# A change to a kernel

A Trainium2 kernel in raw Bass. Each change is traced through the code before it is run; then its result is given, and at the end why.

## The inputs

From the reference program:

~~~python
D_MODEL = 1024
BATCH = 1
SEQ = 256
DEPTH = 1
HEAD_DIM = 64
SWA_HEADS = 8
SWA_KV_HEADS = 2
SWA_WINDOW = 128
SWA_BLOCK = 128
RNN_WIDTH = D_MODEL
RNN_BLOCKS = 16
RNN_BLOCK_WIDTH = RNN_WIDTH // RNN_BLOCKS
RNN_CONV = 4
RGLRU_C = 8.0
MOBA_HEADS = 8
MOBA_BLOCK = 256
MOBA_TOPK = 3
NUM_BUCKETS = 32
MAX_DISTANCE = 2048
D_FF = 2816
FFN_CONV = 3
RMS_EPS = 1e-6
NEG_INF = -1e30
N_BRANCH = 3
SWA_Q = SWA_HEADS * HEAD_DIM
SWA_KV = SWA_KV_HEADS * HEAD_DIM
MOBA_W = MOBA_HEADS * HEAD_DIM
IN_WIDTHS = (SWA_Q, SWA_KV, SWA_KV, RNN_WIDTH, RNN_WIDTH, MOBA_W, MOBA_W, MOBA_W, N_BRANCH * D_MODEL)
IN_OFFSETS = tuple(sum(IN_WIDTHS[:i + 1]) for i in range(len(IN_WIDTHS) - 1))
D_IN = sum(IN_WIDTHS)
D_MIX = SWA_Q + RNN_WIDTH + MOBA_W
DEPTH_2 = 2
MEM_LEN = 256
CONV_D = D_MODEL
CONV_K = 31
N_HEADS = 8
V_DIM = 2 * HEAD_DIM
QK_D = N_HEADS * 2 * HEAD_DIM
ATTN_D = N_HEADS * V_DIM
Q_BLOCK = 128
N_BUCKETS = 32
MAX_DISTANCE_2 = 128
POOL_WINDOWS = (2, 4, 8, 16)
X_HEADS = 4
def setup_inputs(seed=0):
    out = dict(first_inputs(seed))
    for name, value in second_inputs(seed + 1).items():
        if name != "x":
            out[name + "_2"] = value
    return out
def setup_inputs(seed=0):
    import zlib
    import numpy as np
    out = dict(_drawn_inputs(seed))
    spreads = {}
    factors = {'norm_mix': 5.022,
     'norm_ffn': 2.702,
     'qnorm_a': 8.0,
     'knorm_a': 8.0,
     'sinks': 8.0,
     'rnn_conv_b': 7.56,
     'rnn_gate_a_b': 8.0,
     'rnn_gate_x_b': 8.0,
     'qnorm_c': 8.0,
     'knorm_c': 8.0,
     'ffn_conv_b': 6.599,
     'conv_dw_b_2': 2.894,
     'conv_ln_b_2': 6.385,
     'attn_lam_2': 5.036}
    for name, (base, spread) in spreads.items():
        noise = np.random.default_rng([zlib.crc32(name.encode()), seed]).standard_normal(out[name].shape)
        drawn = base * np.exp(spread * noise) if base else spread * noise
        out[name] = __import__('jax').numpy.asarray(drawn.astype(out[name].dtype))
    for name, factor in factors.items():
        out[name] = (out[name] * factor).astype(out[name].dtype)
    return out
~~~

## The kernel

This version passes the check below. Parts that the changes do not touch are left out, as marked.

~~~python
import math
from contextlib import ExitStack
import concourse.bass as bass
from concourse import mybir
F32 = mybir.dt.float32
F32R = mybir.dt.float32r
ALU = mybir.AluOpType
ACT = mybir.ActivationFunctionType
AX_X = mybir.AxisListType.X
P = 128
T = 256
TT = T // P
D = 1024
NF = D // P
DFF = 2816
HD = 64
LINE = 384
# ... lines 18 to 20 left out
CONV_K = 31
RNN_K = 4
FFN_K = 3
LAYERS = 2
UNIT_KT = 4
COLS = 256
RAW = 6
# ... lines 28 to 32 left out
W_IN_1 = dict(qa=(0, 512), ka=(512, 128), va=(640, 128), xr=(768, 1024), yr=(1792, 1024), qc=(2816, 512),
              kc=(3328, 512), vc=(3840, 512), g=(4352, 3072))
# ... lines 35 to 40 left out
        at = 0
# ... lines 42 to 60 left out
def plan(stop=None):
    S = []
# ... lines 63 to 71 left out
    def add(kind, **k):
        S.append((kind, k))
    def gemm(w, col, kts, x, evac, ft0=0, form="F", cols=COLS, side=(), src=None, **k):
# ... lines 75 to 78 left out
        for j in range(n):
            nk = min(per, kts - j * per)
            u = dict(k, n=len(units), w=w, col=col, kt0=j * per, nkt=nk, x=x, ft0=ft0, form=form, cols=cols,
                     pair=p["id"], first=j == 0, last=j == n - 1, src=src)
# ... lines 83 to 100 left out
        for kind, k in S:
# ... lines 102 to 104 left out
        for kind, k in S:
# ... lines 106 to 108 left out
        for kind, k in S:
# ... lines 110 to 117 left out
    def split(buf, gen, src, fts=NF, ft0=0, **k):
# ... lines 119 to 187 left out
        if cfg in ("swa", "moba"):
# ... lines 189 to 206 left out
    def done(tag):
        return stop == tag
    def residual(key, form, **k):
        xv[0] += 1
        pending.append(dict(key=key, form=form, v=xv[0], **k))
# ... lines 212 to 230 left out
    for n in range(3, NF):
        first, second, sums = mod_vector(n, initial, 2 * n)
# ... lines 233 to 237 left out
    add("turn_x")
# ... lines 239 to 241 left out
    add("log_exp")
    add("x_rstd")
# ... lines 244 to 249 stand in the diff
    add("adapt", key="b1h", rstd="b1x", shift=0, scale=1, norm="norm_mix", after=None, v=0)
    def z1(name, j, evac, form="F", cols=COLS, **k):
        gemm("w_in", W_IN_1[name][0] + j * COLS, NF, ("H", "b1h"), evac, form=form, cols=cols, **k)
    waiting, normed = [], []
    def qk_units(name, n, dst, gain):
# ... lines 255 to 314 left out
    def mod_slots(chunks):
        slots, behind = [], []
        for n in chunks:
            s = new_stat()
            first, second, sums = mod_vector(n, s, 0)
# ... lines 320 to 322 left out
    add("hankel", which=0, l=0, after=None)
    xy, swa_in, moba_in = collect(inputs_xy), collect(inputs_swa), collect(inputs_moba)
    moba_in = spread(moba_in, attention("swa", 4))
    moba_in.append(("hankel", dict(which=1, l=0, after=("scores", "swa", 3))))
    xr_units = 1 + max(i for i, (kind, _) in enumerate(xy) if kind == "evac_xr")
# ... lines 328 to 333 stand in the diff
    first = len(moba) * 3 // 7
    rest = xy[xr_units:] + swa_in + moba_in + spread(oa, moba[:first])
    rest = spread(rest, rnn_slots())
    rest += spread(collect(merge_b), moba[first:])
    def merge_c():
        split("G", "oc", "qc", fts=4, ft0=4)
# ... lines 340 to 381 left out
                add("gain", key=key, l=l, row=(1, 7)[i], tile="f2", after=("unit", units[-1]["n"]))
# ... lines 383 to 390 left out
    def mixer(l):
# ... lines 392 to 405 left out
        def queries_pool():
            after = readers.get("G")
# ... lines 408 to 441 left out
        add("gain", key=key, l=l, row=3, tile="m", after=("turned", f"diff{l}", 7, 0))
# ... lines 443 to 451 left out
        for c in range(4):
            start = len(S)
            gemm("w_out_2", c * COLS, NF, ("H", key + "o"), "evac_ytok", form="T", c=c, yk=key, l=l)
            if c in (1, 2):
                first = next(i for i in range(start, len(S)) if S[i][0] == "unit")
# ... lines 457 to 476 left out
        add("gain", key=key, l=l, row=5, tile="c", after=("unit", readers["M"]))
# ... lines 478 to 507 left out
def build(nc, a, out, scratch, marks, final, stop=None):
    steps, splits, raws, stat_before = plan(stop)
    ctx = ExitStack()
    sb = lambda name, shape, dt=F32: ctx.enter_context(nc.sbuf_tensor(name, shape, dt))
    RAWB = sb("raw_weights", [P, RAW, UNIT_KT, COLS])
# ... lines 513 to 516 left out
    RX, RY, RQ = sb("rstd_x", [P, T]), sb("rstd_y", [P, T]), sb("rstd_q", [P, 2, T])
    RT = sb("rstd_tok", [P, TT])
    ASQ = sb("small_squares", [P, 2, 2, T])
    CT = sb("param_cols", [P, NCOLS])
    HALFB = sb("half_gate_bias", [P, 2 * NF])
# ... lines 522 to 528 stand in the diff
    RYT = sb("rstd_y_tok", [P, TT])
    NM, DEN, RD, ES = sb("neg_max", [P, 4]), sb("den", [P, 4]), sb("rden", [P, 4]), sb("sink_exp", [P, 4])
    HH, HL = sb("h_hi", [P, NF, T], F32R), sb("h_lo", [P, NF, T], F32R)
    def overlay(**shapes):
        with ExitStack() as c:
            return {n: c.enter_context(nc.sbuf_tensor(n, *(s if isinstance(s, tuple) else (s,)), F32)
                                       if not isinstance(s, tuple) else nc.sbuf_tensor(n, s[0], s[1]))
# ... lines 536 to 545 stand in the diff
                   fe1=[P, 2, T], hf1=[P, 2, 2, T])
# ... lines 547 to 559 stand in the diff
    ROWS = ASQ[:, 0].rearrange("p a t -> p (a t)")[:, 0:T].rearrange("p (b q) -> p b q", b=TT)
    GAIN = {"f2": o_f2["gain_f"][:], "m": o_m["k"][:, 0:4, :].rearrange("p f t -> p (f t)"), "c": o_c["gain_c"][:]}
    RT8 = sb("adapt_gain", [P, NF])
    MGS = {"b1": SQ[:], "m": o_m["pu"][:]}
    last_x = max(k["v"] for kind, k in steps if kind == "update_x")
    GP = ctx.enter_context(nc.psum_tensor("gemm_ps", [P, 2, 2, 512], F32))
    PB = ctx.enter_context(nc.psum_tensor("misc_ps", [P, 4, 512], F32))
    GPF = GP[:].rearrange("p a b c -> p (a b c)")
    PBF = PB[:].rearrange("p a b -> p (a b)")
    STAT = PB[:, 3, :]
# ... lines 570 to 576 stand in the diff
        "pe_setup", "pool_setup"]
    sems = {n: ctx.enter_context(nc.semaphore(n)) for n in names}
    count = {}
    def up(name, reached=None, by=1):
        count[name] = count.get(name, 0) + by
        if reached is not None:
            marks[reached] = (name, count[name])
        return count[name]
    def mark(reached, name):
        marks[reached] = (name, count[name])
    def at(*reached):
        assert reached in marks or not final, reached
        return marks.get(reached, (None, 1))[1]
    def done(reached):
        assert reached in marks or not final, reached
        name, value = marks.get(reached, (names[0], 1))
        return sems[name], value
# ... lines 594 to 600 left out
    BUF = {"x": X, "y": Y, "qa": o_b1["qa"], "ka": o_b1["ka"], "qc": o_b1["qc"], "kc": o_b1["kc"], "va": o_b1["va"],
# ... lines 602 to 610 left out
    def unit_of(buf, i, u):
        if u["cols"] <= COLS:
# ... lines 613 to 618 stand in the diff
            kt = i // 2 if cfg == "swa" else i
            vcol = (lambda m: (i // 2) * HD) if cfg == "swa" else (lambda m: (2 * i + m) * HD)
# ... lines 621 to 634 stand in the diff
                    v=[[v[:, b, (2 * i + f) * P:(2 * i + f + 1) * P] for b in (0, 1)] for f in (0, 1)],
                    hank=None, E=o_c["e3"], PT=o_c["pt3"], o=q[:, 2 * i:2 * i + 2, :], causal=False, pack="cross",
                    hname=None)
    def scores_at(c, qt, m, nk):
        return PB[:, qt, 0:nk] if c["maps"] == 1 else PB[:, m, P * qt:P * qt + nk]
# ... lines 640 to 645 left out
    def ready_of(k):
        src, f, gen = k["src"], k["f"], k["gen"]
# ... lines 648 to 666 left out
    def _(sp):
# ... lines 668 to 670 left out
        src = {"norm_mix": a["norm_mix"], "norm_ffn": a["norm_ffn"], "b_mod": a["b_mod"],
               "rnn_conv_w": a["rnn_conv_w"], "rnn_conv_b": a["rnn_conv_b"], "gate_a_b": a["rnn_gate_a_b"],
               "gate_x_b": a["rnn_gate_x_b"], "lambda": a["rnn_lambda"], "ffn_conv_w": a["ffn_conv_w"],
               "ffn_conv_b": a["ffn_conv_b"]}
# ... lines 675 to 679 left out
        def load_rows(tiles, sem, mark):
            for i in tiles:
                for name, at_, n in ROW_TILES[i][1]:
# ... lines 683 to 689 left out
                    first = used.get(name, 0)
                    used[name] = first + n
                    flat = bass.AP(tensor=ap.tensor, offset=ap.offset + first * P, ap=[[P, n], [1, P]])
                    sp.dma_start(o_set["rows"][at_:at_ + n, i, :], flat).then_inc(sems[sem], 16)
                    up(sem, mark, by=16)
        for u in raws:
            r = u["raw"]
            if r == RAW:
                sp.dma_start(IDENT[:], a["ident"]).then_inc(sems["ident_in"], 16)
                up("ident_in", ("ident",), by=16)
# ... lines 700 to 707 stand in the diff
                load_rows(range(1, len(ROW_TILES)), "rows_in2", ("rows2",))
            if r >= RAW:
                sp.wait_ge(*done(("free", r - RAW)))
            w = W_DRAM[u["w"]](u).rearrange("(k p) n -> p k n", p=P)
            if u["src"] == "mod":
                sp.dma_start(mod_raw(r), w[:, :, u["col"]:u["col"] + P]).then_inc(sems[f"raw_landed{r % RAW}"], 16)
# ... lines 714 to 716 left out
            dst = RAWB[:, r % RAW, 0:u["nkt"], :] if u["src"] == "dup" else unit_of(RAWB, r % RAW, u)
            sem = f"raw_landed{r % RAW}"
# ... lines 719 to 729 left out
            sp.dma_start(out[0].rearrange("(t p) d -> p t d", p=P)[:, :, s], XT[:, :, s]).then_inc(sems["y_out"], 16)
            up("y_out", by=16)
        sp.wait_ge(sems["y_out"], count["y_out"])
    @block.tensor
    def _(pe):
# ... lines 735 to 742 left out
                pe.wait_ge(sems["vec_split"], at("split", "H", k["key"], f - 4))
# ... lines 744 to 775 left out
        def pe_unit(u):
# ... lines 777 to 783 left out
                    pe.wait_ge(sems["vec_setup"], at("x", 0, 3))
            ps = GP[:, u["pair"] % 2, :, :]
# ... lines 786 to 816 left out
        def pe_window(k):
            ps, u, g = STAT.rearrange("p (a t) -> p a t", a=2), BUF["pt"], k["g"]
            stat_free(k["s"])
            pe.wait_ge(*done(("tm", "pt", k["l"], g * COLS)))
            pe.wait_ge(sems["windows_in"], at("win", k["l"]))
# ... lines 822 to 827 left out
        def pe_params(k):
            if k["part"] == 0:
                pe.wait_ge(sems["ident_in"], at("ident"))
# ... lines 831 to 837 stand in the diff
            t.then_inc(sems["pe_setup"], 1)
            up("pe_setup", ("rows_T", k["part"]))
        def pe_turn_x(k):
            pe.wait_ge(sems["x_in"], at("xtok"))
# ... lines 842 to 851 left out
            pe.wait_ge(sems["vec_setup"], at("cc"))
# ... lines 853 to 861 left out
            pe.wait_ge(sems["vec_mod"], at("mod_partial", k["turn"]))
# ... lines 863 to 869 left out
            pe.wait_ge(sems["bias_in"], at("bias_in"))
            pe.wait_ge(sems["vec_setup"], at("relb"))
            pe.wait_ge(sems["act_norm"], at("rstd", "b1x"))
            pe.wait_ge(sems["act_setup"], at("cols", 0))
# ... lines 874 to 881 left out
            pe.wait_ge(sems["vec_setup"], at("ones"))
# ... lines 883 to 888 left out
            pe.wait_ge(sems["vec_setup"], at("ones"))
# ... lines 890 to 902 left out
        def pe_qk_norm(k):
            stat_free(k["s"])
            pe.wait_ge(sems["act_drain"], at("asq", k["dst"], k["ft"]))
            pe.wait_ge(sems["consts_in"], at("consts"))
            mm = pe.matmul(STAT[:, :], HEADS[:], ASQ[:, k["b"]].rearrange("p a t -> p (a t)"), start=True, stop=True)
            mm.then_inc(sems["pe_norm"], 1)
            up("pe_norm", ("stat", k["s"]))
        def pe_scores(k):
            c = att(k["cfg"], k["i"])
# ... lines 912 to 921 stand in the diff
            elif k["cfg"][:4] == "diff":
                pe.wait_ge(sems["vec_drain"], at("fm", "q", int(k["cfg"][-1]), k["i"] // 2 * 2))
# ... lines 924 to 926 left out
            for qt in range(2):
                nk = P * (qt + 1) if c["causal"] else T
                for m in range(c["maps"]):
                    ps = scores_at(c, qt, m, nk)
                    if c["pack"] == "cross":
                        for f in (0, 1):
# ... lines 933 to 940 stand in the diff
            c, m = att(k["cfg"], k["i"]), k["m"]
            pe.wait_ge(sems["vec_attn"], at("probs", k["cfg"], k["i"]))
# ... lines 943 to 952 left out
            mm.then_inc(sems["pe_attn"], 1)
            up("pe_attn", ("turned", k["cfg"], k["i"], m))
        def pe_pv(k):
# ... lines 956 to 961 left out
            PT = c["PT"]
# ... lines 963 to 972 left out
            mm.then_inc(sems["pe_attn"], 1)
# ... lines 974 to 980 left out
            mm.then_inc(sems["pe_attn"], 1)
# ... lines 982 to 985 left out
            pe.wait_ge(sems["blocks_in"], at("blocks"))
            pe.wait_ge(sems["pool_setup"], at("bd_zero"))
# ... lines 988 to 1007 left out
            pe.wait_ge(sems["mem_in"], at("memt", k["l"]))
# ... lines 1009 to 1022 left out
        parts = dict(unit=pe_unit, warm=pe_warm, window=pe_window, params=pe_params, turn_x=pe_turn_x, mod=pe_mod, mod_col=pe_mod_col, bias=pe_bias, stat=pe_stat, x_stat=pe_x_stat, turn_h=pe_turn_h, x_tok=pe_x_tok, x_row=pe_x_row,
# ... lines 1024 to 1026 left out
        for kind, k in steps:
# ... lines 1028 to 1030 left out
    def _(act):
# ... lines 1032 to 1046 left out
        def act_setup(k):
            act.wait_ge(sems["c_in"], at("c_in"))
            act.activation(o_set["sgc"][:], o_set["c_cols"][:], ACT.Tanh, scale=0.5).then_inc(sems["act_setup"], 1)
            act.wait_ge(sems["act_setup"], up("act_setup", ("c_tanh",)))
        def act_params(k):
# ... lines 1052 to 1054 left out
                act.copy(CT[:, at_:at_ + n], PBF[:, i * P:i * P + n]).then_inc(sems["act_setup"], 1)
                act.wait_ge(sems["act_setup"], up("act_setup", ("cols", k["part"])))
            if k["part"] == 0:
                act.activation(o_set["spt"][:, 0, :], col("lambda", 0, 8), ACT.Abs).then_inc(sems["act_setup"], 1)
                act.wait_ge(sems["act_setup"], up("act_setup"))
                act.activation(o_set["spt"][:, 0, :], o_set["spt"][:, 0, :], ACT.Exp, scale=-1.0).then_inc(sems["act_setup"], 1)
                act.wait_ge(sems["act_setup"], up("act_setup", ("sp_exp",)))
                act.mul(HALFB[:, 0:8], col("gate_a_b", 0, 8), 0.5).then_inc(sems["act_setup"], 1)
                act.wait_ge(sems["act_setup"], up("act_setup"))
                act.mul(HALFB[:, 8:16], col("gate_x_b", 0, 8), 0.5).then_inc(sems["act_setup"], 1)
                act.wait_ge(sems["act_setup"], up("act_setup", ("half_bias",)))
                act.wait_ge(sems["vec_setup"], at("lam_sum"))
                act.activation(o_set["lams"][:], o_set["lams"][:], ACT.Exp).then_inc(sems["act_setup"], 1)
                act.wait_ge(sems["act_setup"], up("act_setup", ("lam_exp",)))
# ... lines 1069 to 1076 stand in the diff
            p = k["p"]
            of_x = k["src"] == "x"
            squares = SQ if of_x else o_c["msq"]
            act.wait_ge(*done(("x", k["v"], p) if of_x else ("memf", k["key"][:2], p // 2)))
# ... lines 1081 to 1089 left out
            act.wait_ge(sems["vec_setup"], at("eps"))
# ... lines 1091 to 1094 left out
        def act_adapt(k):
            for f in range(NF):
                act.wait_ge(sems["vec_norm"], at("adapted", k["key"], f))
                if k["after"] is not None:
                    act.wait_ge(sems["gemm_done"], at("unit", k["after"]))
                act.activation(HH[:, f, :], Y[:, f, :], ACT.Identity, bias=MODC[:, 8 * k["shift"] + f:8 * k["shift"] + f + 1]).then_inc(sems["act_split"], 1)
                up("act_split", ("split_hi", "H", k["key"], f))
        def act_split(k):
            h = xbuf(k["buf"], k["gen"])[0]
            f = k["f"]
# ... lines 1105 to 1110 stand in the diff
            act.activation(h[:, k["ft0"] + f, :], src, ACT.Copy, scale=col(c[0], c[1] + f) if c else scale).then_inc(sems["act_split"], 1)
            up("act_split", ("split_hi", k["buf"], k["gen"], k["ft0"] + f))
        def act_evac_y(k):
            act.wait_ge(sems["gemm_done"], at("unit", k["last_unit"]))
            ft = k["ft"]
            act.copy(Y[:, ft:ft + 2, :], slot(k["id"])).then_inc(sems["act_drain"], 1)
# ... lines 1117 to 1130 left out
        def act_y_rstd(k):
            n, bias = (4.0, EPS[:, 2:3]) if k["half"] else (1.0, EPS[:, 0:1])
# ... lines 1133 to 1172 left out
            act.copy(BUF[k["dst"]][:, :, k["c0"]:k["c0"] + k["cols"]], GP[:, k["id"] % 2, :, 0:k["cols"]]).then_inc(sems["act_drain"], 1)
            up("act_drain", ("evac", k["id"]))
            mark(("tm", k["dst"], 0), "act_drain")
        def act_softmax(k):
            c = att(k["cfg"], k["i"])
            act.wait_ge(sems["vec_attn"], at("max", k["cfg"], k["i"]))
            for qt in range(2):
                nk = P * (qt + 1) if c["causal"] else T
                for m in range(c["maps"]):
                    j = 2 * qt + m
                    act.activation(c["E"][:, qt, m, 0:nk], scores_at(c, qt, m, nk), ACT.Exp, bias=NM[:, j:j + 1], accum_out=DEN[:, j:j + 1]).then_inc(sems["act_attn"], 1)
# ... lines 1184 to 1189 left out
            act.wait_ge(sems["pe_attn"], at("turned", k["cfg"], k["i"], m))
            n = 512 if c["pack"] == "cross" else 384
            act.copy(c["PT"][:, m * n:(m + 1) * n], TURN[:, 0:n]).then_inc(sems["act_attn"], 1)
# ... lines 1193 to 1195 left out
                act.wait_ge(sems["pe_attn"], at("o_ps", k["cfg"], k["i"]))
# ... lines 1197 to 1199 left out
            act.wait_ge(sems["pe_attn"], at("stat", k["s"]))
# ... lines 1201 to 1222 left out
        def act_rnn_gate(k):
            f = k["f"]
            act.wait_ge(sems["pe_rnn"], at("gates", f))
            act.wait_ge(sems["act_setup"], at("half_bias"))
            if f >= 2:
                act.wait_ge(sems["vec_rnn"], at("m2", f - 2))
            for g in range(2):
                act.activation(o_b1["rg"][:, f % 2, g, :], STAT[:, g * T:(g + 1) * T], ACT.Tanh, scale=0.5,
                               bias=HALFB[:, 8 * g + f:8 * g + f + 1]).then_inc(sems["act_rnn"], 1)
# ... lines 1232 to 1269 left out
        def act_up1(k):
# ... lines 1271 to 1277 left out
            act.copy(o_f1["up"][:, v, :, FFN_K - 1:], slot(k["id"])).then_inc(sems["act_drain"], 1)
# ... lines 1279 to 1281 left out
            for i in range(2):
                f = 22 * v + 2 * j + i
                act.activation(o_f1["uc"][:, j % 2, v, i, :], slot(k["id"])[:, i, :], ACT.Identity,
                               scale=col("ffn_conv_w", 44 * (FFN_K - 1) + f),
                               bias=col("ffn_conv_b", f)).then_inc(sems["act_drain"], 1)
# ... lines 1287 to 1298 left out
                act.activation(CV[:, f, :], o_m["zp"][:, f, 0:T], ACT.Identity, scale=col(f"dw{k['l']}", f), bias=col(f"dw_b{k['l']}", f)).then_inc(sems["act_conv"], 1)
# ... lines 1300 to 1331 left out
        parts = dict(setup=act_setup, params=act_params, bias=act_bias, log_exp=act_log_exp, square=act_square, x_rstd=act_x_rstd, rstd=act_rstd, adapt=act_adapt,
                     split=act_split, evac_y=act_evac_y, evac_ytok=act_ytok, y_rstd=act_y_rstd, x_tok=act_x_tok, x_rstd_tok=act_x_rstd_tok, x_row=act_x_row, evac_qk=act_evac_qk, qk_norm=act_qk_norm,
# ... lines 1334 to 1336 left out
                     hid_split=act_hid_split, conv31=act_conv31, cln_mean=act_cln_mean, cln_var=act_cln_var,
                     cln_out=act_cln_out, window=act_window, evac_pool_w=act_evac_pool_w)
        for kind, k in steps:
# ... lines 1340 to 1352 left out
    def _(dve):
# ... lines 1354 to 1365 left out
            dve.wait_ge(sems["act_setup"], at("c_tanh"))
            sg = o_set["sgc"][:]
            dve.scalar_tensor_tensor(out=sg, in0=sg, scalar=1.0, in1=o_set["c_cols"][:], op0=ALU.add, op1=ALU.mult).then_inc(sems["vec_setup"], 1)
            dve.wait_ge(sems["vec_setup"], up("vec_setup"))
            dve.tensor_scalar(CC[:], sg, 0.5, None, ALU.mult).then_inc(sems["vec_setup"], 1)
            dve.wait_ge(sems["vec_setup"], up("vec_setup", ("cc",)))
            dve.memset(ONES[:], 1.0).then_inc(sems["vec_setup"], 1)
            dve.wait_ge(sems["vec_setup"], up("vec_setup", ("ones",)))
            dve.memset(EPS[:, 0:1], RMS_EPS).then_inc(sems["vec_setup"], 1)
            dve.wait_ge(sems["vec_setup"], up("vec_setup"))
            dve.memset(EPS[:, 1:2], LN_EPS).then_inc(sems["vec_setup"], 1)
            dve.wait_ge(sems["vec_setup"], up("vec_setup"))
            dve.memset(EPS[:, 2:3], 4 * RMS_EPS).then_inc(sems["vec_setup"], 1)
            dve.wait_ge(sems["vec_setup"], up("vec_setup", ("eps",)))
            dve.memset(o_set["relb"][32:33, :], 1.0).then_inc(sems["vec_setup"], 1)
            dve.wait_ge(sems["vec_setup"], up("vec_setup", ("relb",)))
            dve.wait_ge(sems["small_in"], at("small"))
            dve.tensor_scalar(SINK[:], o_set["sinks_in"][:], -1.0, None, ALU.mult).then_inc(sems["vec_setup"], 1)
            dve.wait_ge(sems["vec_setup"], up("vec_setup"))
            lam = o_set["lamb"][:].rearrange("p (a two d) -> p a two d", two=2, d=HD)
            dve.tensor_tensor(o_set["lamp"][:], lam[:, :, 0, :], lam[:, :, 1, :], ALU.mult).then_inc(sems["vec_setup"], 1)
            dve.wait_ge(sems["vec_setup"], up("vec_setup"))
            dve.tensor_reduce(o_set["lams"][:], o_set["lamp"][:], AX_X, ALU.add).then_inc(sems["vec_setup"], 1)
            dve.wait_ge(sems["vec_setup"], up("vec_setup", ("lam_sum",)))
        def vec_turn_x(k):
# ... lines 1391 to 1393 left out
                dve.tensor_copy(X[:, 2 * p:2 * p + 2, :].rearrange("p f t -> p (f t)"), GPF[:, 2 * p * T:(2 * p + 2) * T]).then_inc(sems["vec_setup"], 1)
                dve.wait_ge(sems["vec_setup"], up("vec_setup", ("x", 0, p)))
            dve.wait_ge(sems["act_setup"], at("sp_exp"))
            e, y, y2, s, t = (o_set["spt"][:, i, :] for i in range(5))
            dve.tensor_scalar(y, e, 2.0, None, ALU.add).then_inc(sems["vec_setup"], 1)
# ... lines 1399 to 1427 left out
        def vec_params(k):
# ... lines 1429 to 1431 left out
            dve.wait_ge(sems["act_setup"], at("cols", 1))
            g = col("qk_gain", 0, 4)
            for i, by in enumerate((HD ** -0.5, 1.0, HD ** -0.5, 1.0)):
                dve.tensor_scalar(QG[:, i:i + 1], g[:, i:i + 1], by, None, ALU.mult).then_inc(sems["vec_setup"], 1)
                dve.wait_ge(sems["vec_setup"], up("vec_setup"))
# ... lines 1437 to 1442 stand in the diff
            acc, raw = ACC[:, u["turn"] % 2, :], RAWB[:, u["raw"] % RAW]
            dve.wait_ge(*done(("landed", u["raw"])))
            if u["half"] == 0 and u["turn"] >= 2:
                dve.wait_ge(sems["pe_mod"], at("mod_added", u["turn"] - 2))
            for kt in range(UNIT_KT):
                c = CC[:, u["kt0"] + kt:u["kt0"] + kt + 1]
                if kt == 0 and u["half"] == 0:
                    dve.tensor_scalar(acc, raw[:, kt, :], c, None, ALU.mult).then_inc(sems["vec_mod"], 1)
# ... lines 1451 to 1455 left out
        def vec_mod_sum(k):
            s = slice(k["first"], k["first"] + k["count"])
            dve.wait_ge(sems["pe_mod"], at("mod_cols", k["s"]))
            dve.wait_ge(sems["act_setup"], at("cols", 0))
            dve.tensor_tensor(MODC[:, s], STAT[:, 0:k["count"]], col("b_mod", k["first"], k["count"]), ALU.add).then_inc(sems["vec_mod"], 1)
            dve.wait_ge(sems["vec_mod"], up("vec_mod", ("stat_read", k["s"])))
        def vec_adapt(k):
# ... lines 1463 to 1465 left out
            dve.wait_ge(sems["vec_norm"], up("vec_norm"))
# ... lines 1467 to 1474 stand in the diff
                    if g < 0:
# ... lines 1476 to 1478 left out
                    dve.scalar_tensor_tensor(out=HL[:, g, :], in0=Y[:, g, :], scalar=MODC[:, c:c + 1], in1=HH[:, g, :], op0=ALU.add, op1=ALU.subtract).then_inc(sems["vec_norm"], 1)
                    up("vec_norm", ("split", "H", k["key"], g))
        def vec_split(k):
# ... lines 1482 to 1558 left out
        def vec_softmax(k):
# ... lines 1560 to 1562 left out
            for qt in range(2):
                nk = P * (qt + 1) if c["causal"] else T
# ... lines 1565 to 1587 left out
            E = c["E"]
            if c["pack"] == "diff":
# ... lines 1590 to 1593 left out
                for qt in range(2):
                    nk = P * (qt + 1)
                    dve.tensor_scalar(E[:, qt, 1, 0:nk], E[:, qt, 1, 0:nk], RD[:, 2 * qt + 1:2 * qt + 2], None, ALU.mult).then_inc(sems["vec_attn"], 1)
                    second.append(up("vec_attn"))
                for qt in range(2):
                    nk = P * (qt + 1)
# ... lines 1600 to 1602 left out
            else:
                for qt in range(2):
                    nk = P * (qt + 1) if c["causal"] else T
# ... lines 1606 to 1769 left out
        def vec_conv31(k):
            l = k["l"]
            pair = (k["f"], k["f"] + 1)
# ... lines 1773 to 1819 left out
        def vec_mem_turn(k):
            half = k["half"]
            dve.wait_ge(sems["pe_norm"], at("mem_ps", k["l"], half))
# ... lines 1823 to 1829 stand in the diff
                     evac_gate=vec_evac_gate, evac_branch=vec_evac_branch, evac_ffn_gate=vec_ffn_gate,
                     evac_ffn_val=vec_ffn_val, evac_up1=vec_up1, pads2=vec_pads2,
                     evac_glu=vec_glu, window=vec_window, evac_pool_w=vec_pool_w,
                     cln_mean=vec_cln_mean, cln_out=vec_cln_out, mem_turn=vec_mem_turn)
        for kind, k in steps:
# ... lines 1835 to 1847 left out
    def _(pool):
        def pool_setup(k):
            pool.dma_start(o_set["sinks_in"][:], bass.AP(tensor=a["sinks"].tensor, offset=0, ap=[[0, P], [1, 8]])).then_inc(sems["small_in"], 16)
            up("small_in", by=16)
            pool.dma_start(o_set["lamb"][:], bass.AP(tensor=a["attn_lam_2"].tensor, offset=0, ap=[[0, P], [1, LAYERS * 4 * HD]])).then_inc(sems["small_in"], 16)
            up("small_in", ("small",), by=16)
            pool.dma_start(o_set["onehot"][:], a["onehot"]).then_inc(sems["bias_in"], 16)
            up("bias_in", by=16)
            pool.dma_start(o_set["relb"][0:32, 0:16], a["rel_bias"]).then_inc(sems["bias_in"], 16)
# ... lines 1857 to 1878 stand in the diff
            pool.memset(o_b1["bd"][:], 0.0).then_inc(sems["pool_setup"], 1)
            pool.wait_ge(sems["pool_setup"], up("pool_setup", ("bd_zero",)))
            for g, n in enumerate(("rnn_gate_a_w", "rnn_gate_x_w")):
                w = a[n][0].rearrange("(f two) k n -> two k f n", two=2)
                for h in range(2):
                    pool.dma_start(o_b1["bd"][h * HD:(h + 1) * HD, :, g, h * HD:(h + 1) * HD], w[h]).then_inc(sems["blocks_in"], 16)
                    up("blocks_in", ("blocks",), by=16)
        def pool_hid_split(k):
# ... lines 1887 to 1889 left out
            pool.wait_ge(sems["act_ffn"], at("hid_hi", k["gen"], k["j"]))
            pool.tensor_tensor(l_[:, s, :], src, h[:, s, :], ALU.subtract).then_inc(sems["hidden_rest"], 1)
            up("hidden_rest", ("split", "HID", k["gen"], 2 * k["j"]))
            mark(("split", "HID", k["gen"], 2 * k["j"] + 1), "hidden_rest")
        def pool_gain(k):
            pool.wait_ge(*done(k["after"]))
            src = a["norm_g_2"][k["l"], k["row"]]
            pool.dma_start(GAIN[k["tile"]], bass.AP(tensor=src.tensor, offset=src.offset, ap=[[0, P], [1, D]])).then_inc(sems["gain_in"], 16)
            up("gain_in", ("gain", k["key"]), by=16)
        def pool_mem_load(k):
# ... lines 1900 to 1906 stand in the diff
    ctx.close()
OUT_SHAPE = (1, T, D)
def shape_constants():
# ... lines 1910 to 1932 left out
    return {"ident": np.eye(P, dtype=np.float32), "flip": np.ascontiguousarray(np.eye(P, dtype=np.float32)[::-1]),
            "headsum": heads, "onehot": np.ascontiguousarray(onehot), "windows": windows}
def declare(nc, arrays):
# ... lines 1936 to 1942 stand in the diff
    from concourse.bass_utils import run_bass_kernel_spmd
    arrays = {n: np.ascontiguousarray(v) for n, v in inputs.items()} | shape_constants()
# ... lines 1945 to 1950 left out
~~~

## The check

Each version is built for the chip and then run in the instruction-level simulator with its race detector on. The run must end, and the outputs must be finite and agree with the reference within bounds. A version can fail by a data race, a semaphore race, a deadlock, NaN or inf, wrong values, a read of memory that it has not written, or a refusal by the build. The simulator fills memory that was never written with NaN and refuses most reads of bytes that still belong to an earlier tile.

## Change 1, to the kernel above

~~~diff
--- before.py
+++ after.py
@@ -244,6 +244,7 @@
     S += first_mods[8:16]
     add("bias")
     S += first_mods[16:-1]
+    add("bias_rest")
     for m in range(AHEAD):
         add("presplit", m=m)
     S += first_mods[-1:]
@@ -328,6 +329,7 @@
     S += xy[:xr_units]
     def oa_part():
         split("G", "oa", "qa", fts=4)
+        add("hankel_late", after=("split", "G", "oa", 3))
         merge_ab()
     oa = collect(oa_part)
     moba = attention("moba", 4)
@@ -522,7 +524,9 @@
     MODC = sb("mod_cols", [P, 48])
     ACC = sb("mod_partial", [P, 2, COLS])
     CC, SP4, QG = sb("silu_c", [P, NF]), sb("softplus4", [P, NF]), sb("qk_gains", [P, 4])
-    ONES, IDENT, FLIP, HEADS = (sb(n, [P, P]) for n in ("ones", "ident", "flip", "headsum"))
+    ONES, IDENT = (sb(n, [P, P]) for n in ("ones", "ident"))
+    FLIP = sb("flip", [P, P], F32R)
+    HEADS = sb("headsum", [P, P])
     EPS = sb("eps", [P, 4])
     LAM, SINK = sb("neg_lam", [P, LAYERS]), sb("neg_sinks", [P, 8])
     SX, SY, SS = sb("x_sums", [P, TT]), sb("y_sums", [P, TT, 4]), sb("y_sum", [P, TT])
@@ -536,10 +540,10 @@
                     for n, s in shapes.items()}
     R = F32R
     o_set = overlay(rows=[P, len(ROW_TILES), P], xtok=[P, TT, D], onehot=[33, 3, LINE], relb=[33, 24],
-                    lines=[8, 3, LINE], lamb=[P, LAYERS * 4 * HD], lamp=[P, LAYERS * 2, HD], lams=[P, LAYERS * 2],
+                    lines_hi=([8, 3, LINE], R), lines_lo=([8, 3, LINE], R), lamb=[P, LAYERS * 4 * HD], lamp=[P, LAYERS * 2, HD], lams=[P, LAYERS * 2],
                     spt=[P, 6, NF], sgc=[P, NF], sinks_in=[P, 8], c_cols=[P, NF])
     o_b1 = overlay(gh=([P, NF, T], R), gl=([P, NF, T], R), qa=[P, 4, T], ka=[P, 2, T], va=[P, TT, 128],
-                   qc=[P, 4, T], kc=[P, 4, T], vc=[P, TT, 512], hank1=[P, 8, T], e1=[P, 2, 2, 2, T], pt1=[P, 768],
+                   qc=[P, 4, T], kc=[P, 4, T], vc=[P, TT, 512], hank1=([P, 8, T], R), e1=[P, 2, 2, 2, T], pt1=[P, 768],
                    xr=[P, NF, RNN_K - 1 + T], xc=[P, NF, T], s_all=[P, NF, T], rg=[P, 2, 2, T],
                    gt1=[P, 2, 2, T], bd=[P, NF, 2, P])
     o_f1 = overlay(hidh=([P, 22, T], R), hidl=([P, 22, T], R), up=[P, 2, 2, T + FFN_K - 1], uc=[P, 2, 2, 2, T],
@@ -547,13 +551,15 @@
     o_f2 = overlay(hidh2=([P, 22, T], R), hidl2=([P, 22, T], R), fa=[P, 2, 2, T], fe=[P, 2, 2, T], fb=[P, 2, T],
                    hf=[P, 2, 2, T], gain_f=[P, D])
     o_m = overlay(gh2=([P, NF, T], R), gl2=([P, NF, T], R), q=[P, NF, T], k=[P, NF, T], v=[P, TT, D],
-                  hank2=[P, 8, T], e2=[P, 2, 2, T], pt2=[P, 384], zp=[P, NF, CONV_K - 1 + T],
+                  hank2=([P, 8, T], R), e2=[P, 2, 2, T], pt2=[P, 384], zp=[P, NF, CONV_K - 1 + T],
                   pu=[P, NF, T], tmp2=[P, NF, T], gt2=[P, 2, 2, T], bt2=[P, 2, T],
                   win=[P, 4, T + P])
     o_c = overlay(mh=([P, NF, T], R), ml=([P, NF, T], R), xq=[P, NF, T], xk=[P, NF, T], xv=[P, TT, D],
                   e3=[P, 2, 2, T], pt3=[P, 2 * 512], memt=[P, TT, D], memf=[P, NF, T],
                   msq=[P, NF, T], rm=[P, T], gain_c=[P, D])
     o_b1["bt1"] = o_b1["rg"][:, 0]
+    o_b1["hank_late"] = overlay(below_late=[P, 4 * NF, T // 2], hank_late=([P, 4, T], R))["hank_late"]
+    o_m["hank2_rest"] = overlay(below_rest=[P, 18032], hank2_rest=([P, 8, T], R))["hank2_rest"]
     XT = Y[:].rearrange("p f t -> p (f t)").rearrange("p (b d) -> p b d", b=TT)
     YT = X[:].rearrange("p f t -> p (f t)").rearrange("p (b d) -> p b d", b=TT)
     CV = X
@@ -570,7 +576,7 @@
     TURN = PB[:, 2, :]
     PV = PB[:, 2, :]
     names = [f"raw_landed{i}" for i in range(RAW)] + [
-        "consts_in", "ident_in", "x_in", "bias_in", "small_in", "windows_in", "hankel_in", "gain_in", "line_out", "mem_in", "rows_in", "blocks_in", "y_out",
+        "consts_in", "ident_in", "x_in", "bias_in", "small_in", "windows_in", "hankel_in", "gain_in", "line_out", "flip_in", "mem_in", "rows_in", "blocks_in", "y_out",
         "weights_rounded", "weights_rest", "gemm_done", "act_drain", "vec_drain", "act_norm", "vec_norm", "pe_norm",
         "act_attn", "vec_attn", "pe_attn", "act_rnn", "vec_rnn", "pe_rnn", "act_ffn", "vec_ffn", "act_split",
         "vec_split", "act_conv", "vec_conv", "hidden_rest", "vec_mod", "c_in", "rows_in2", "act_gelu", "vec_gelu", "pe_mod", "act_setup", "vec_setup",
@@ -613,6 +619,12 @@
             return buf[:, i, 0:u["nkt"], 0:u["cols"]]
         wide = buf[:, i].rearrange("p k n -> p (k n)").rearrange("p (k n) -> p k n", n=u["cols"])
         return wide[:, 0:u["nkt"], :]
+    def bias_of(cfg, h):
+        if cfg == "swa":
+            return o_b1["hank1"][:, h, :], o_b1["gl"][:, h, :]
+        if cfg == "moba":
+            return o_b1["hank1"][:, h, :], o_b1["gh"][:, 4 + h, :] if h < 4 else o_b1["hank_late"][:, h - 4, :]
+        return o_m["hank2"][:, h, :], o_m["hank2_rest"][:, h, :]
     def att(cfg, i):
         if cfg in ("swa", "moba"):
             q, k, v = (o_b1["qa"], o_b1["ka"], o_b1["va"]) if cfg == "swa" else (o_b1["qc"], o_b1["kc"], o_b1["vc"])
@@ -621,14 +633,14 @@
             return dict(maps=2, q=[q[64 * m:64 * m + 64, i, :] for m in (0, 1)],
                         k=[k[64 * m:64 * m + 64, kt, :] for m in (0, 1)],
                         v=[[v[:, b, vcol(m):vcol(m) + HD] for b in (0, 1)] for m in (0, 1)],
-                        hank=o_b1["hank1"], head=[2 * i, 2 * i + 1], E=o_b1["e1"][:, i % 2], PT=o_b1["pt1"], o=q[:, i, :],
-                        causal=True, pack="pair", hname=("hank", 0 if cfg == "swa" else 1, 0))
+                        hank=[bias_of(cfg, 2 * i), bias_of(cfg, 2 * i + 1)], E=o_b1["e1"][:, i % 2], PT=o_b1["pt1"], o=q[:, i, :],
+                        causal=True, pack="pair", hname=("hank", 0, 0) if cfg == "swa" else ("hank", 1, 0) if i < 2 else ("hank_late",))
         l = int(cfg[-1])
         if cfg[:4] == "diff":
             q, k, v = o_m["q"], o_m["k"], o_m["v"]
             return dict(maps=2, q=[q[64 * m:64 * m + 64, i, :] for m in (0, 1)],
                         k=[k[64 * m:64 * m + 64, i, :] for m in (0, 1)],
-                        v=[[v[:, b, i * P:(i + 1) * P] for b in (0, 1)]], hank=o_m["hank2"], head=[i, i],
+                        v=[[v[:, b, i * P:(i + 1) * P] for b in (0, 1)]], hank=[bias_of(cfg, i)] * 2,
                         E=o_m["e2"], PT=o_m["pt2"], o=q[:, i, :], causal=True, pack="diff", hname=("hank", 2, l))
         q, k, v = o_c["xq"], o_c["xk"], o_c["xv"]
         return dict(maps=1, q=[[q[:, 2 * i + f, :] for f in (0, 1)]], k=[[k[:, 2 * i + f, :] for f in (0, 1)]],
@@ -700,8 +712,6 @@
                 load_rows((0,), "rows_in", ("rows",))
                 sp.dma_start(o_set["xtok"][:], a["x"][0].rearrange("(t p) d -> p t d", p=P)).then_inc(sems["x_in"], 16)
                 up("x_in", ("xtok",), by=16)
-                sp.dma_start(FLIP[:], a["flip"]).then_inc(sems["consts_in"], 16)
-                up("consts_in", by=16)
                 sp.dma_start(HEADS[:], a["headsum"]).then_inc(sems["consts_in"], 16)
                 up("consts_in", ("consts",), by=16)
             if r == 2 * NF + 3:
@@ -831,7 +841,7 @@
                 pe.wait_ge(sems["rows_in"], at("rows"))
             else:
                 pe.wait_ge(sems["rows_in2"], at("rows2"))
-                pe.wait_ge(sems["act_setup"], at("lines_read"))
+                pe.wait_ge(sems["vec_setup"], at("lines_lo"))
             for i in ((0,) if k["part"] == 0 else range(1, len(ROW_TILES))):
                 n = ROW_TILES[i][0]
                 t = pe.transpose(PBF[:, i * P:i * P + n], o_set["rows"][0:n, i, :], IDENT[0:n, 0:n])
@@ -912,10 +922,16 @@
             if state["scores"] is not None:
                 pe.wait_ge(sems["act_attn"], at("exps", *state["scores"]))
             else:
-                pe.wait_ge(sems["act_setup"], at("lines_read"))
+                pe.wait_ge(sems["vec_setup"], at("lines_lo"))
             state["scores"] = (k["cfg"], k["i"])
             if c["hname"] is not None:
+                pe.wait_ge(sems["flip_in"], at("flip"))
                 pe.wait_ge(sems["hankel_in"], at(*c["hname"]))
+                for m in range(c["maps"]):
+                    for n, part in enumerate(c["hank"][m]):
+                        for qt in range(2):
+                            nk = P * (qt + 1)
+                            pe.matmul(scores_at(c, qt, m, nk), FLIP[:], part[:, T - nk:T], start=n == 0 and qt == 0, stop=False, skip_group_check=True)
             if k["cfg"] in ("swa", "moba"):
                 pe.wait_ge(sems["vec_norm"], at("qk", "qa" if k["cfg"] == "swa" else "qc", k["i"] // 2 * 2))
                 pe.wait_ge(sems["vec_norm"], at("qk", "ka", 0))
@@ -933,8 +949,7 @@
                             mm = pe.matmul(ps, c["q"][0][f][:, qt * P:(qt + 1) * P], c["k"][0][f], start=f == 0,
                                            stop=f == 1)
                     else:
-                        pe.matmul(ps, c["q"][m][:, qt * P:(qt + 1) * P], c["k"][m][:, 0:nk], start=True, stop=False)
-                        mm = pe.matmul(ps, FLIP[:], c["hank"][:, c["head"][m], T - nk:T], start=False, stop=True)
+                        mm = pe.matmul(ps, c["q"][m][:, qt * P:(qt + 1) * P], c["k"][m][:, 0:nk], start=False, stop=True, skip_group_check=True)
             mm.then_inc(sems["pe_attn"], 1)
             up("pe_attn", ("scores", k["cfg"], k["i"]))
         def pe_turn(k):
@@ -1069,8 +1084,8 @@
         def act_bias(k):
             act.wait_ge(sems["pe_setup"], at("lines_ps"))
             for i in range(3):
-                act.copy(o_set["lines"][:, i, :], PB[0:8, i, 0:LINE]).then_inc(sems["act_setup"], 1)
-                act.wait_ge(sems["act_setup"], up("act_setup", ("lines_read",)))
+                act.copy(o_set["lines_hi"][:, i, :], PB[0:8, i, 0:LINE]).then_inc(sems["act_setup"], 1)
+                up("act_setup", ("lines_hi",))
         def act_log_exp(k):
             act.preload_act_table_set("natural_log_exp_and_others")
         def act_square(k):
@@ -1105,6 +1120,8 @@
             act.wait_ge(*done(ready_of(k)))
             if k["after"] is not None:
                 act.wait_ge(sems["gemm_done"], at("unit", k["after"]))
+            if k["gen"] == "ob" and f == 4:
+                act.wait_ge(sems["pe_attn"], at("scores", "moba", 1))
             src = source(k)
             c = k.get("col")
             scale = 0.5 if k.get("half") else 1.0
@@ -1437,6 +1454,11 @@
             for l in range(LAYERS):
                 dve.tensor_scalar(col(f"subln{l}"), col(f"subln{l}"), 1.0 - lam_init(l), None, ALU.mult).then_inc(sems["vec_setup"], 1)
                 dve.wait_ge(sems["vec_setup"], up("vec_setup"))
+        def vec_bias_rest(k):
+            dve.wait_ge(sems["act_setup"], at("lines_hi"))
+            for i in range(3):
+                dve.tensor_tensor(o_set["lines_lo"][:, i, :], PB[0:8, i, 0:LINE], o_set["lines_hi"][:, i, :], ALU.subtract).then_inc(sems["vec_setup"], 1)
+                up("vec_setup", ("lines_lo",))
         def vec_mod(u):
             if u["by"] == "tensor":
                 return
@@ -1467,8 +1489,9 @@
             dve.tensor_tensor(a8, a8, col(k["norm"], 0, 8), ALU.mult).then_inc(sems["vec_norm"], 1)
             dve.wait_ge(sems["vec_norm"], up("vec_norm"))
             dve.wait_ge(sems["act_norm"], at("rstd", k["rstd"]))
-            dve.wait_ge(sems["line_out"], at("lines_out"))
             for f in range(NF):
+                if f == NF - 1:
+                    dve.wait_ge(sems["line_out"], at("lines_out"))
                 dve.scalar_tensor_tensor(out=Y[:, f, :], in0=X[:, f, :], scalar=a8[:, f:f + 1], in1=RX[:], op0=ALU.mult, op1=ALU.mult).then_inc(sems["vec_norm"], 1)
                 up("vec_norm", ("adapted", k["key"], f))
                 for g in ((f - 1,) if f < NF - 1 else (f - 1, f)):
@@ -1823,7 +1846,7 @@
             dve.tensor_copy(o_c["memf"][:, 4 * half:4 * half + 4, :].rearrange("p f t -> p (f t)"),
                             PBF[:, 0:1024]).then_inc(sems["vec_norm"], 1)
             up("vec_norm", ("memf", f"l{k['l']}", half))
-        parts = dict(setup=vec_setup, params=vec_params, turn_x=vec_turn_x, mod=vec_mod, mod_sum=vec_mod_sum, adapt=vec_adapt, split=vec_split,
+        parts = dict(setup=vec_setup, bias_rest=vec_bias_rest, params=vec_params, turn_x=vec_turn_x, mod=vec_mod, mod_sum=vec_mod_sum, adapt=vec_adapt, split=vec_split,
                      residual=vec_residual, evac_ytok=vec_ytok, update_x=vec_update_x, row_wide=vec_row_wide, rstd_cols=vec_rstd_cols, evac_qk=vec_evac_qk, qk_norm=vec_qk_norm,
                      evac_scaled=vec_scaled, evac_v2=vec_v2, softmax=vec_softmax, pv=vec_pv, subln=vec_subln,
                      pads1=vec_pads1, pads_f1=vec_pads_f1, rnn_conv=vec_rnn_conv, rnn_in=vec_rnn_in, rnn_mult=vec_rnn_mult, evac_yr=vec_evac_yr, gelu=vec_gelu, conv31=vec_conv31, rnn_scan=vec_rnn_scan,
@@ -1857,22 +1880,37 @@
             up("bias_in", by=16)
             pool.dma_start(o_set["relb"][0:32, 16:24], a["rel_bias_2"]).then_inc(sems["bias_in"], 16)
             up("bias_in", ("bias_in",), by=16)
-        def pool_bias(k):
-            pool.wait_ge(sems["act_setup"], at("lines_read"))
-            pool.dma_start(scratch.rearrange("i h j -> h i j"), o_set["lines"][:]).then_inc(sems["line_out"], 16)
+            pool.dma_start(FLIP[:], a["flip"]).then_inc(sems["flip_in"], 16)
+            up("flip_in", ("flip",), by=16)
+        def pool_bias_rest(k):
+            pool.wait_ge(sems["act_setup"], at("lines_hi"))
+            pool.dma_start(scratch[0].rearrange("i h j -> h i j"), o_set["lines_hi"][:]).then_inc(sems["line_out"], 16)
+            up("line_out", by=16)
+            pool.wait_ge(sems["vec_setup"], at("lines_lo"))
+            pool.dma_start(scratch[1].rearrange("i h j -> h i j"), o_set["lines_lo"][:]).then_inc(sems["line_out"], 16)
             up("line_out", ("lines_out",), by=16)
+        def bias_rows(dst, part, which, first, n, reached):
+            src = bass.AP(tensor=scratch.tensor, offset=((part * 3 + which) * 8 + first) * LINE, ap=[[1, P], [LINE, n], [1, T]])
+            pool.dma_start(dst, src).then_inc(sems["hankel_in"], 16)
+            up("hankel_in", reached, by=16)
         def pool_hankel(k):
             pool.wait_ge(sems["line_out"], at("lines_out"))
             pool.wait_ge(sems["vec_setup"], at("setup_end"))
             if k["after"] is not None:
                 pool.wait_ge(*done(k["after"]))
-            dst = o_m["hank2"] if k["which"] == 2 else o_b1["hank1"]
-            src = bass.AP(tensor=scratch.tensor, offset=k["which"] * 8 * LINE, ap=[[1, P], [LINE, 8], [1, T]])
-            pool.dma_start(dst[:], src).then_inc(sems["hankel_in"], 16)
-            up("hankel_in", ("hank", k["which"], k["l"]), by=16)
-            if k["which"] == 2:
+            which, reached = k["which"], ("hank", k["which"], k["l"])
+            bias_rows((o_m["hank2"] if which == 2 else o_b1["hank1"])[:], 0, which, 0, 8, None)
+            if which == 0:
+                bias_rows(o_b1["gl"][:], 1, which, 0, 8, reached)
+            if which == 1:
+                bias_rows(o_b1["gh"][:, 4:8, :], 1, which, 0, 4, reached)
+            if which == 2:
+                bias_rows(o_m["hank2_rest"][:], 1, which, 0, 8, reached)
                 pool.dma_start(o_m["win"][:], a["windows"]).then_inc(sems["windows_in"], 16)
                 up("windows_in", ("win", k["l"]), by=16)
+        def pool_hankel_late(k):
+            pool.wait_ge(*done(k["after"]))
+            bias_rows(o_b1["hank_late"][:], 1, 1, 4, 4, ("hank_late",))
         def pool_blocks(k):
             pool.wait_ge(sems["line_out"], at("lines_out"))
             pool.wait_ge(sems["vec_setup"], at("setup_end"))
@@ -1900,7 +1938,7 @@
             pool.wait_ge(sems["vec_split"], at(*k["after"]))
             pool.dma_start(o_c["memt"][:], a["mem_2"][0].rearrange("(t p) d -> p t d", p=P)).then_inc(sems["mem_in"], 16)
             up("mem_in", ("memt", k["l"]), by=16)
-        parts = dict(setup=pool_setup, bias=pool_bias, hankel=pool_hankel, gain=pool_gain, mem_load=pool_mem_load, hid_split=pool_hid_split, pads1=pool_blocks)
+        parts = dict(setup=pool_setup, bias_rest=pool_bias_rest, hankel=pool_hankel, hankel_late=pool_hankel_late, gain=pool_gain, mem_load=pool_mem_load, hid_split=pool_hid_split, pads1=pool_blocks)
         for kind, k in steps:
             if kind in parts:
                 parts[kind](k)
@@ -1936,7 +1974,7 @@
     aps = {n: nc.dram_tensor(f"in_{n}_dram", v.shape, mybir.dt.from_np(v.dtype), kind="ExternalInput").ap()
            for n, v in arrays.items()}
     out = nc.dram_tensor("out_0_dram", OUT_SHAPE, F32, kind="ExternalOutput").ap()
-    return aps, out, nc.dram_tensor("bias_lines", (3, 8, LINE), F32, kind="Internal").ap()
+    return aps, out, nc.dram_tensor("bias_lines", (2, 3, 8, LINE), F32R, kind="Internal").ap()
 def kernel(**inputs):
     import numpy as np
     import concourse.bacc as bacc
~~~

### Trace

1. Hunks in order.
 - Plan: `bias_rest` is added after `first_mods[16:-1]`; `hankel_late` is added between the `oa` split and `merge_ab`.
 - `FLIP` becomes F32R. `lines` becomes `lines_hi` and `lines_lo`. `hank1` and `hank2` become F32R. `hank_late` and `hank2_rest` are placed over existing bytes.
 - Semaphore `flip_in` is new.
 - `bias_of` and `att` return hi/lo pairs; moba i=2,3 wait on `("hank_late",)`.
 - SP drops the FLIP load; Pool gains it.
 - `pe_params` and `pe_scores` wait on `lines_lo`; the bias matmuls come first in each score bank.
 - ACT writes hi and DVE writes lo. `ob` f=4 waits for scores moba 1. The adapt wait on `line_out` moves to f=7.
 - Pool writes two scratch parts and issues more `hankel_in` DMAs. Scratch is `(2, 3, 8, LINE)` F32R.

2. Are the casts legal? FLIP goes from an fp32 DRAM input to F32R. The Trainium skill's DMA page says a float32r destination always casts, and a cast needs a DMA issued from GpSimd. FLIP, both scratch writes and `bias_rows` are all on `pool`. This closes. DVE takes one PSUM input, `PB[0:8, i, ...]`, and one SBUF input for `lines_lo`, which is legal.

3. Do the addresses in scratch agree? The offset is `((part * 3 + which) * 8 + first) * LINE`. For part 1, which 1, first 4 that is (4*8+4)*384 = 13824, which is `scratch[1][1][4]`. The last offset read in a line is 127+255 = 382 < 384. Swa head 7 reads lo from `gl[:, 7]`. Moba heads 0..3 read lo from `gh[:, 4..7]`, and heads 4..7 from `hank_late[:, 0..3]`. The conditional in `bias_of` applies only to the second tuple member. This closes.

4. Does accumulation survive? For two maps, bank m holds qt=0 in columns 0:128 and qt=1 in 128:384. The start flag is set only for n=0, qt=0. It clears the bank's bits and writes 0:128. Then n=0, qt=1 finds clear bits and overwrites; n=1 adds to both; the q·k matmuls add with `start=False`. There is one start per bank, so nothing clears a live sum. Cross has `hname=None` and keeps its own starts.

5. Who orders banks 0..2 at first use? Transposes of params part 1 write `PBF[:, 128...]`, gated by `at("lines_lo")`. DVE has then read all three banks, and it waited on `lines_hi` itself. The first bias matmuls now precede the `qk` waits. Could ACT still be reading the part 1 transposes? PE's earlier `pe_qk_norm` waits on `act_drain` for `asq`; if part 1 precedes that step, ACT's self-waited `cols` copies are done. The step position of part 1 is left out, but `qk_norm` scales with `QG`, made from those columns. Later scores wait on `exps` of the previous ones.

6. Overlay bytes. `hank_late` starts at 32*128*4 = 16384, exactly `qa` (after gh 8192 and gl 8192), and is 4096 long like `qa`. Its DMA waits for `("split", "G", "oa", 3)`, the last reader of `qa`. `hank2_rest` starts at 18032*4 = 72128. In `o_m`, gh2, gl2, q, k, v, hank2 give 49152; e2 53248; pt2 54784; zp (8*286*4 = 9152) 63936; pu 72128. So it is exactly `tmp2`. The users of `tmp2` are left out, so that lifetime stays open.

7. Lifetimes of `gl` and `gh`. Split `oa` f writes `gl[:, f]` once the output of i=f exists; scores for head f ran at i=f//2, earlier. The write to `gh[:, 4]` by `ob` f=4 waits for scores moba 1, the last reader of `gh[:, 4:8]`. Whether that score step precedes it depends on `spread`, whose body is left out; 3/7 of moba is placed before `merge_b`, which favours no deadlock.

8. Does `qa`, evacuated at byte 16384, overwrite lines still being read by the scratch DMAs? DVE waits for `line_out` = 32 before writing `Y[:, 7, :]`. A full-K unit on H needs f=7, so its evacuation is later. Both scratch DMAs count, and only the total is waited on. This closes.

9. Semaphore `hankel_in`. Hankel 0 raises it to 32 by two DMAs, and PE waits for 32. Hankel 1 waits for scores swa 3, so all PE waits for 32 have passed. It issues hi (`hank1`) and lo (`gh[:, 4:8]`), target 64. PE's scores moba 0 and 1 wait for 64. `hankel_late` adds 16, target 80.

10. Can the late DMA be in flight while 64 is awaited? Its only wait is `pool.wait_ge(*done(k["after"]))`, with after = split `oa` 3. No `pool.wait_ge` on `hankel_in` follows hankel 1. Split `oa` 3 needs the swa 3 output, which needs neither hankel 1 DMA. So semaphore edges alone allow 32 + 16 (hi) + 16 (late) = 64 while lo is still landing. The DMA page warns of this: DMAs sharing a semaphore can fill each other's count, and placing them on one queue does not order their completions.

11. Does some engine order it indirectly? It would if `softmax` of moba 0 stood before split `oa` 3 on DVE or ACT, since that softmax needs scores moba 0, which waited for 64. `oa` begins with its four split steps, then `hankel_late`, then the units and evacuations of `merge_ab`. `spread(oa, moba[:first])` puts 3/7 of moba's steps into that list. By the fourth of `oa`'s steps only about one or two moba steps would be placed under an even spread, and the softmax is at best the second. An order there is possible but unlikely; `spread` and `attention` are left out, so it cannot be settled.

12. For layer 2, `hank2` and `hank2_rest` are waited on as one total, and the next layer's load follows the earlier attention. `flip_in` has a single DMA. Only `hankel_late` leaves an intermediate threshold exposed.

13. Weighing. Arithmetic, banks, casts and byte placement close. The riskiest point is the wait for 64 on `hankel_in`, which the third DMA's increments can help meet, with no printed line ordering that DMA after the wait. It depends on the unseen interleaving. The lifetime of `tmp2` and the `ob` wait are smaller risks. The likeliest failure is expected to be a semaphore race on `hankel_in`; a pass remains quite possible if moba 0's softmax precedes the last `oa` split.

Verdict before the run: it fails with a semaphore race (chance of passing: 48 in 100).

### Result

The version failed with a semaphore race.

~~~text
SemaphoreRace: Pool (I-33265) increments semaphore 112:hankel_in from 64 to 80 and is not ordered after PE (I-3072)'s wait for it >= 64, which can be met by Pool (I-33262) (incremented it to 48), Pool (I-33263) (incremented it to 64) and also by Pool (I-33263) (incremented it to 64) and this update: on hardware the wait may pass after either.
~~~

## Trying a fix

Steps 9 and 10 found it. Pool I-33262 (to 48) and I-33263 (to 64) fit their two hankel 1 loads, and I-33265 (64 to 80) their `hankel_late` load. PE I-3072 is the wait for 64 that the late load can help meet. The late load needs its own semaphore.

~~~diff
--- before.py
+++ after.py
@@ -577,5 +577,5 @@
     PV = PB[:, 2, :]
     names = [f"raw_landed{i}" for i in range(RAW)] + [
-        "consts_in", "ident_in", "x_in", "bias_in", "small_in", "windows_in", "hankel_in", "gain_in", "line_out", "flip_in", "mem_in", "rows_in", "blocks_in", "y_out",
+        "consts_in", "ident_in", "x_in", "bias_in", "small_in", "windows_in", "hankel_in", "hankel_late_in", "gain_in", "line_out", "flip_in", "mem_in", "rows_in", "blocks_in", "y_out",
         "weights_rounded", "weights_rest", "gemm_done", "act_drain", "vec_drain", "act_norm", "vec_norm", "pe_norm",
         "act_attn", "vec_attn", "pe_attn", "act_rnn", "vec_rnn", "pe_rnn", "act_ffn", "vec_ffn", "act_split",
@@ -927,5 +927,5 @@
             if c["hname"] is not None:
                 pe.wait_ge(sems["flip_in"], at("flip"))
-                pe.wait_ge(sems["hankel_in"], at(*c["hname"]))
+                pe.wait_ge(*done(c["hname"]))
                 for m in range(c["maps"]):
                     for n, part in enumerate(c["hank"][m]):
@@ -1890,8 +1890,8 @@
             pool.dma_start(scratch[1].rearrange("i h j -> h i j"), o_set["lines_lo"][:]).then_inc(sems["line_out"], 16)
             up("line_out", ("lines_out",), by=16)
-        def bias_rows(dst, part, which, first, n, reached):
+        def bias_rows(dst, part, which, first, n, reached, sem="hankel_in"):
             src = bass.AP(tensor=scratch.tensor, offset=((part * 3 + which) * 8 + first) * LINE, ap=[[1, P], [LINE, n], [1, T]])
-            pool.dma_start(dst, src).then_inc(sems["hankel_in"], 16)
-            up("hankel_in", reached, by=16)
+            pool.dma_start(dst, src).then_inc(sems[sem], 16)
+            up(sem, reached, by=16)
         def pool_hankel(k):
             pool.wait_ge(sems["line_out"], at("lines_out"))
@@ -1911,5 +1911,5 @@
         def pool_hankel_late(k):
             pool.wait_ge(*done(k["after"]))
-            bias_rows(o_b1["hank_late"][:], 1, 1, 4, 4, ("hank_late",))
+            bias_rows(o_b1["hank_late"][:], 1, 1, 4, 4, ("hank_late",), "hankel_late_in")
         def pool_blocks(k):
             pool.wait_ge(sems["line_out"], at("lines_out"))
~~~

With `hankel_late_in`, the late load raises no count that PE's wait for 64 reads, and moba heads 4 to 7 wait for 16 on a semaphore raised once. `done` picks the semaphore from the mark. The later `hankel_in` targets fall by 16 and stay matched through `up`. One more semaphore is a small cost. The lifetime of `tmp2` under `hank2_rest` and the `ob` wait rest on left-out lines and could still show a hidden fault, yet a pass is likelier. Chance of passing: 77 in 100.

The patched version passed the check.

The pass confirms that the wait for 64 and the late load no longer share a count, though the patched version was not run on a chip. It cures the fault without adding a wait, so the late load may still overlap the hankel 1 loads and no part of the change is given up. The cost is one more semaphore. The pass does not test the hunks singly. The printed lines show no other place to mend.

## Why change 1 failed

The rule that a wait must not be meetable by different sets of increments comes from the message. The Trainium skill's DMA page adds that one queue does not order completions. Before the change each bias load was one DMA, and hankel 1 was issued only after scores swa 3, past the wait for hankel 0. A chip could be harmed: PE could read unlanded rows of `gh[:, 4:8]` (not run).

The trace in hindsight. The verdict before the run was right, and steps 9 and 10 decided it. Step 11 rested on the left-out `spread` and `attention`; its "one or two moba steps" was a guess, and the result settles only that no order protected the wait for 64. Steps 6 and 7 also leaned on left-out lines: the readers of `tmp2`, and whether scores moba 1 is placed before `ob` f=4. The patched version keeps both arrangements unchanged, and its pass settles them for the simulator only. Step 5's place of params part 1 was likewise unseen.

To carry over. When a change adds a DMA on a semaphore that already has waits at lower totals, check that its increments are ordered after each such wait, or after the increments which that wait counted. A wait on an unrelated event, or the same queue, does not give that order.
